# A change to a kernel

A Trainium2 kernel in Tile. Each change is traced through the code before it is run; then its result is given, and at the end why.

## The inputs

From the reference program:

~~~python
D_MODEL = 1024
BATCH = 1
SEQ = 1024
DEPTH = 1
MIX_WIDTH = D_MODEL
HG_HEADS = 4
HG_DK = 128
HG_DV = 128
HG_KEY_WIDTH = HG_HEADS * HG_DK
HG_VAL_WIDTH = HG_HEADS * HG_DV
HG_CHUNK = 64
ATT_HEADS = 8
ATT_KV_HEADS = 2
ATT_GROUP = ATT_HEADS // ATT_KV_HEADS
ATT_HD = 64
ATT_Q_WIDTH = ATT_HEADS * ATT_HD
ATT_KV_WIDTH = ATT_KV_HEADS * ATT_HD
WINDOW = 128
ATT_BLOCK = 128
HG_COLS = 2 * HG_KEY_WIDTH + 2 * HG_VAL_WIDTH
ATT_COLS = ATT_Q_WIDTH + 2 * ATT_KV_WIDTH
IN_COLS = HG_COLS + ATT_COLS
D_FF = 2816
CONV_W = 3
EPS = 1e-6
POOL_WINDOWS = (2, 4, 8, 16)
N_POOL_GROUPS = len(POOL_WINDOWS)
POOL_GROUP_DIM = D_MODEL // 8
POOL_W = N_POOL_GROUPS * POOL_GROUP_DIM
FOX_HEADS = 8
FOX_HEAD_DIM = 64
FOX_W = FOX_HEADS * FOX_HEAD_DIM
Q_BLOCK = 128
OFF_POOL = 0
OFF_Q = OFF_POOL + POOL_W
OFF_K = OFF_Q + FOX_W
OFF_V = OFF_K + FOX_W
OFF_F = OFF_V + FOX_W
OFF_GP = OFF_F + FOX_HEADS
OFF_GF = OFF_GP + D_MODEL
IN_W = OFF_GF + D_MODEL
N_MEM = 256
X_HEADS = 4
def setup_inputs(seed=0):
    out = dict(first_inputs(seed))
    for name, value in second_inputs(seed + 1).items():
        if name != "x":
            out[name + "_2"] = value
    return out
def setup_inputs(seed=0):
    import zlib
    import numpy as np
    out = dict(_drawn_inputs(seed))
    spreads = {}
    factors = {'b_attn': 3.208,
     'hg_norm_w': 4.715,
     'sinks': 8.0,
     'norm_ffn_w': 3.562,
     'conv_b': 4.933,
     'conv_b_2': 8.0}
    for name, (base, spread) in spreads.items():
        noise = np.random.default_rng([zlib.crc32(name.encode()), seed]).standard_normal(out[name].shape)
        drawn = base * np.exp(spread * noise) if base else spread * noise
        out[name] = __import__('jax').numpy.asarray(drawn.astype(out[name].dtype))
    for name, factor in factors.items():
        out[name] = (out[name] * factor).astype(out[name].dtype)
    return out
~~~

## The kernel

This version passes the check below. Parts that the changes do not touch are left out, as marked.

~~~python
from contextlib import ExitStack
import numpy as np
import concourse.bass as bass
import concourse.tile as tile
from concourse import mybir
F32 = mybir.dt.float32
F32R = mybir.dt.float32r
BF16 = mybir.dt.bfloat16
U8 = mybir.dt.uint8
AF = mybir.ActivationFunctionType
ALU = mybir.AluOpType
AX = mybir.AxisListType
# ... lines 13 to 16 left out
DFF = 2816
NFF = DFF // P
# ... lines 19 to 30 left out
def shape_constants():
    ident = np.eye(P, dtype=np.float32)
    q = np.arange(P)[:, None]
    kk = np.arange(2 * P)[None, :]
    dist = q + P - kk
    band = np.where((dist >= 0) & (dist < P), 0.0, NEG).astype(np.float32)
    causal = np.where(np.arange(P)[None, :] <= q, 0.0, NEG).astype(np.float32)
    reset = np.ones((P, 512), np.float32)
    reset[:, ::P] = 0.0
    cnt = np.zeros((P, 4, 16), np.float32)
    for g, w in enumerate((2, 4, 8, 16)):
        cnt[:, g, :] = (1.0 / np.minimum(np.arange(16) + 1, w)).astype(np.float32)
    f = np.concatenate([ident, band, causal, reset, cnt.reshape(P, 64)], axis=1)
    masks = []
    s = np.arange(P)
    for half in LEVELS:
        seg = s // (2 * half)
        first = (s % (2 * half)) < half
        m = np.zeros((P, 64), np.float32)
        for c in range(64):
            m[:, c] = (seg == c // half) & first
        masks.append(m)
    masks.append(np.eye(P, dtype=np.float32))
    return np.ascontiguousarray(f), np.ascontiguousarray(np.concatenate(masks, axis=1))
CF_ID, CF_BAND, CF_CAUS, CF_RST, CF_CNT = 0, 128, 384, 512, 1024
CF_N = 1088
PAIRED = (0, 1, 2, 4, 5, 3, 6, 7)
HEAD, NPAIR, TAIL = 2, 8, 4
GATES = (range(0, 3), range(3, 7), range(7, 10), range(10, 16))
class Build:
    def __init__(self, ctx, tc, A, dbg=None):
        self.tc, self.nc, self.A, self.ctx = tc, tc.nc, A, ctx
        self.dbg = dbg or {}
        self.PE, self.V, self.ACT, self.SP = tc.nc.tensor, tc.nc.vector, tc.nc.scalar, tc.nc.sync
        self.units = []
        self.n_load = self.n_split = self.n_take = 0
        self.raw = {}
        self.hl = {}
        self.n_hl = 5
        self.n_raw = 4
        self.SA = 1
        self.n_any = 0
        self.wd = {}
        self.hid_done = [0, 0]
    def unit(self, shape, src, dest=None, ready=None, pair=False):
        self.units.append(dict(shape=shape, src=src, dest=dest, ready=ready, pair=pair))
    def unit_b(self, ap, c0, pair=False):
        self.unit((8, P), lambda t: [(t, ap[:, c0:c0 + P].rearrange("(k p) c -> p k c", p=P))], pair=pair)
    def unit_a(self, ap, k0, c0, nk=2, nc_=512, dest=None):
        self.unit(
            (nk, nc_),
            lambda t: [(t, ap[k0 * P:(k0 + nk) * P, c0:c0 + nc_].rearrange("(k p) c -> p k c", p=P))],
            dest,
        )
    def pump(self):
        while True:
            self.loads()
            if self.n_split >= min(self.n_load, self.n_take + self.SA):
                return
            u = self.units[self.n_split]
            a, c = u["shape"]
            if u["pair"]:
                return
            if u["dest"] is not None:
                name, i = u["dest"]
                if not hasattr(self, name):
                    return
                hi, lo = getattr(self, name)(i)
            else:
                hi, lo = self.hl_tile(a, c)
            self.split(hi, lo, self.raw.pop(self.n_split))
            self.hl[self.n_split] = (hi, lo)
            self.n_split += 1
    def hl_tile(self, a, c):
        hl = self.hl_p.tile([P, 2, a, c], F32R, tag="hl", name="hl")
        return hl[:, 0], hl[:, 1]
    def split(self, hi, lo, t):
        if len(hi.shape) == 4:
            t = t.rearrange("p (c k) t -> p c k t", c=2)
        self.ACT.copy(hi, t)
        self.V.tensor_tensor(out=lo, in0=t, in1=hi.bitcast(F32), op=ALU.subtract)
    def take_pair(self):
        V = self.V
# ... lines 114 to 124 stand in the diff
        x = self.hl_tile(8, P)
        self.split(*x, r1)
        op.update(S1=part(x, lo4), A22=part(x, hi4))
        s2 = self.nrm.tile([P, 4, P], F32, tag="gbc", name="s2", bufs=2)
        sub(s2, r1[:, hi4], r0[:, lo4])
        op["S2"] = self.hl_tile(4, P)
        self.split(*op["S2"], s2)
        sub(r0[:, hi4], r0[:, hi4], s2)
# ... lines 133 to 142 stand in the diff
            if u["ready"] is not None and not u["ready"]():
                return
            a, c = u["shape"]
            t = self.raw_p.tile([P, a, c], F32, tag="raw", name="raw")
            for dst, src in u["src"](t):
                self.SP.dma_start(out=dst, in_=src)
            self.raw[self.n_load] = t
            self.n_load += 1
    def take(self, n=1, ahead=None):
        self.SA = n
        self.pump()
        assert self.n_split >= self.n_take + n, "unit isn't ready"
        r = [self.hl.pop(self.n_take + i) for i in range(n)]
        self.n_take += n
        self.SA = self.n_hl - n if ahead is None else ahead
        self.pump()
        return r[0] if n == 1 else r
    def mm3(self, ps, lhs, rhs, start, stop):
        self.PE.matmul(ps, lhs[0], rhs[0], start=start, stop=False)
        self.PE.matmul(ps, lhs[0], rhs[1], start=False, stop=False)
        self.PE.matmul(ps, lhs[1], rhs[0], start=False, stop=stop)
    def ps(self, name="mm"):
        return self.psm.tile([P, 512], F32, tag="mm", name=name, bufs=3)
    def ps_any(self):
        self.n_any += 1
        return (self.ps, self.pa, self.ps, self.po, self.ps, self.pa)[self.n_any % 6]()
    def pa(self):
        return self.psx.tile([P, 512], F32, tag="pa", name="pa")
    def po(self):
        return self.psm.tile([P, 512], F32, tag="po", name="po", bufs=1)
    def pt(self):
        return self.psx.tile([P, 512], F32, tag="pt", name="pt")
    def form_b(self, hl, rhs, evac, kts=range(8), halves=(0, 1), col=slice(None)):
        for half in halves:
            ps = self.ps()
            kl = list(kts)
            for i, kt in enumerate(kl):
                self.mm3(ps, (hl[0][:, kt, col], hl[1][:, kt, col]), rhs(kt, half), i == 0, i == len(kl) - 1)
            evac(half, ps)
            yield 650.0 * len(kl)
    def rstd(self, ss, n, scale, w, ss2=None):
        G = self.nc.gpsimd
        t = n.tile([P, 4], F32, tag="rt", name="rt")[:, :w]
        y = n.tile([P, 4], F32, tag="ry", name="ry")[:, :w]
        if ss2 is not None:
            G.tensor_tensor(out=ss, in0=ss, in1=ss2, op=ALU.add)
        G.tensor_scalar(out=t, in0=ss, scalar1=scale, scalar2=EPS, op0=ALU.mult, op1=ALU.add)
        G.tensor_tensor(out=y, in0=t, in1=self.mhalf[:, :w], op=ALU.pow)
        return y
    def gvec(self, name, row=0):
        t = self.nrm.tile([P, D], F32, tag="gbc", name="gbc", bufs=2)
        a = self.A[name]
        a = a if len(a.shape) == 2 else a.rearrange("(o d) -> o d", o=1)
        self.SP.dma_start(out=t, in_=a[row:row + 1, :].to_broadcast([P, D]))
        return t
    def norm_a(self, src):
        junk = self.nrm.tile([P, D], BF16, tag="junk", name="junk", bufs=1)
        ss = self.nrm.tile([P, 4], F32, tag="ss", name="ss")
        self.ACT.activation(junk, src, AF.Square, accum_out=ss[:, 0:1])
        return src, self.rstd(ss[:, 0:1], self.nrm, 1.0 / D, 1)
    def norm_a2(self, pss):
        ss = self.nrm.tile([P, 4], F32, tag="ss", name="ss")
        for n, ps in enumerate(pss):
            junk = self.nrm.tile([P, D], BF16, tag="junk", name="junk", bufs=1)
            self.ACT.activation(junk[:, :512], ps, AF.Square, accum_out=ss[:, n:n + 1])
        return pss, self.rstd(ss[:, 0:1], self.nrm, 1.0 / D, 1, ss[:, 1:2])
    def norm_b(self, n, g, out=None):
        src, inv = n
        if out is None:
            out = self.nrm.tile([P, D], F32, tag="xt", name="xt", bufs=2)
        parts = [(src, slice(0, D))] if not isinstance(src, list) else [(p, slice(512 * i, 512 * i + 512)) for i, p in enumerate(src)]
        for p, sl in parts:
            self.V.scalar_tensor_tensor(out=out[:, sl], in0=p, scalar=inv, in1=g[:, sl], op0=ALU.mult, op1=ALU.mult)
        return out
    def stages(self, fs, g=None, lag=0, sink=None, order=range(NT)):
        vals, wait = {}, []
        act = [None, None]
        def fm():
            tt, n = wait.pop(0)
            if sink:
# ... lines 223 to 227 left out
        def cb(at, first=None):
# ... lines 229 to 232 left out
            for i, f in reversed(list(enumerate(fs))):
                if 0 <= at - i < NT:
                    tt = order[at - i]
                    vals[at - i] = f(tt, vals.get(at - i))
                    if g is not None and i == len(fs) - 1:
                        wait.append((tt, vals[at - i]))
# ... lines 239 to 244 left out
    def to_fm(self, xt, hl, t0, n=P):
        for g in range(2):
            pt = self.pa() if g else self.pt()
# ... lines 248 to 252 left out
            self.ACT.copy(hi, v)
# ... lines 254 to 274 left out
    def form_a(self, hls, lhs, evac, tts=range(NT), nk=2, bank=None):
        n = len(hls) * nk
        for tt in tts:
            ps = (bank or self.ps)()
# ... lines 279 to 282 left out
            yield 650.0 * n
# ... lines 284 to 289 left out
        self.raw_p = ctx.enter_context(tc.tile_pool(name="raw", bufs=self.n_raw))
        self.hl_p = ctx.enter_context(tc.tile_pool(name="hl", bufs=self.n_hl))
# ... lines 292 to 294 left out
        self.psm = ctx.enter_context(tc.tile_pool(name="psm", bufs=4, space=bass.MemoryType.PSUM))
        self.psx = ctx.enter_context(tc.tile_pool(name="psx", bufs=2, space=bass.MemoryType.PSUM))
# ... lines 297 to 308 left out
            self.nrm = self.nrm_es.enter_context(self.tc.tile_pool(name="nrm", bufs=10))
# ... lines 310 to 314 left out
    def merge(self, main, side, ratio):
        m = s = 0.0
        m_on = s_on = True
        while m_on or s_on:
            if m_on and (not s_on or s >= m * ratio):
                try:
                    m += next(main)
                except StopIteration:
                    m_on = False
            else:
                try:
                    s += next(side)
                except StopIteration:
                    s_on = False
    def setup(self):
# ... lines 330 to 357 left out
        self.hid_d = [dr(f"hid{i}_d", [NFF, P, S]) for i in range(2)]
# ... lines 359 to 425 left out
    def plan(self):
# ... lines 427 to 439 left out
        for j in range(4):
            def src(t, j=j):
                r = []
                for kv in range(2):
                    c0 = 2048 + kv * 256 + j * 64
                    r.append((t[:, :, kv * 64:kv * 64 + 64], w_in[:, c0:c0 + 64].rearrange("(k p) c -> p k c", p=P)))
# ... lines 446 to 459 left out
        for n in range(2):
            for k in range(2):
                def src(t, n=n, k=k):
                    r = []
                    for kv in range(2):
                        r0 = 512 + kv * 256 + 2 * k * 64
                        r.append((
# ... lines 467 to 494 left out
            self.unit(
                (8, P),
                lambda t, i=i: [
                    (t[:, 0:4, :], wp[:, i * P:(i + 1) * P].rearrange("(k p) c -> p k c", p=P)),
                    (t[:, 4:8, :], wf[:, i * P:(i + 1) * P].rearrange("(k p) c -> p k c", p=P)),
                ],
            )
        wm = A["w_mix_out_2"][0]
        for n in range(2):
            for k in range(4):
                self.unit_a(wm, 2 * k, 512 * n, dest=("wres", k) if n else None)
        wq = A["w_xq_2"][0]
        for i in range(4):
            self.unit_b(wq, P * i)
        wx = A["w_xo_2"][0]
        for n in range(2):
            for k in range(2):
                self.unit_a(wx, 2 * k, 512 * n)
        self.ffn_units(A["w_up_2"][0], 0, A["w_up_2"][0], DFF, A["w_down_2"][0], 1)
    def ffn_units(self, wg, g0, wu, u0, wd, n):
        for i in range(NFF // 2):
            for w, c0 in ((wg, g0), (wu, u0)):
                for j in range(2):
                    self.unit_b(w, c0 + P * (2 * i + j), pair=True)
        self.wd[n] = wd
        for k0, m, dest in ((0, HEAD, False), (NFF - TAIL, TAIL, True)):
            for i in range(k0, k0 + m):
                self.unit((1, S), lambda t, i=i: [(t[:, 0, :], wd[i * P:(i + 1) * P, :])])
            for i in range(k0, k0 + m):
                self.unit(
                    (1, S), lambda t, i=i: [(t[:, 0, :], self.hid_d[n][i])], dest=("hid_tile", i) if dest else None,
                    ready=lambda i=i: self.hid_done[n] > i,
                )
    def ffn_enter(self, old):
        self.ta_es = ExitStack()
        ta = self.ta_es.enter_context(self.tc.tile_pool(name="ta", bufs=1))
        self.arena = self.act_p.tile([P, 8, S], F32, tag="act", name="arena")
        self.n_arena = 6
        t = ta.tile([P, 3, 4, 2, 4, P], F32R, name="ta")
        self.B = dict(
            B11=t[:, 0], B21=t[:, 1], T1=t[:, 2], T4=old[:, 0:4], B22=old[:, 4:8],
        )
    def ffn_sink(self, tt, xt):
        ACT, V, B = self.ACT, self.V, self.B
        s = tt % 4
        raw = self.arena[:, 0:4, :].rearrange("p a (b k c) -> p (a b) k c", b=2, k=4)
        rb = raw[:, s], raw[:, 4 + s]
        def put(name, v, s=s):
            hi, lo = B[name][:, s, 0], B[name][:, s, 1]
            ACT.copy(hi, v)
            V.tensor_tensor(out=lo, in0=v, in1=hi.bitcast(F32), op=ALU.subtract)
        pts = []
        for g in range(2):
            pt = self.pa() if g else self.pt()
            for k in range(4):
                self.PE.transpose(pt[:, k * P:(k + 1) * P], xt[:, (4 * g + k) * P:(4 * g + k + 1) * P], self.ident)
            v = pt.rearrange("p (k t) -> p k t", k=4)
            pts.append(v)
            if tt < 4:
                put(("B11", "B21")[g], v)
                ACT.copy(rb[g], v)
        if tt >= 4:
            t1 = xt.rearrange("p (a k c) -> p a k c", a=2, k=4)
            t3 = self.arena[:, 4:6, :].rearrange("p a (b k c) -> p (a b) k c", b=2, k=4)
            sub = lambda o, a, b: V.tensor_tensor(out=o, in0=a, in1=b, op=ALU.subtract)
            sub(t1[:, 0], pts[0], rb[0])
            put("T1", t1[:, 0])
            ACT.copy(t1[:, 1], pts[0])
            sub(t3[:, s], pts[1], t1[:, 1])
            put("B22", pts[1])
            V.tensor_tensor(out=rb[0], in0=t3[:, s], in1=rb[0], op=ALU.add)
            sub(rb[1], rb[1], rb[0])
            put("T4", rb[1])
            if tt == NT - 1:
                for name, v in (("T2", raw), ("T3", t3)):
                    B[name] = self.hs_p.tile([P, 4, 2, 4, P], F32R, tag="hs", name=name)
                    for i in range(4):
                        put(name, v[:, i], i)
    def ffn_up(self, n, conv_w, conv_b, fn, conv_u, nff):
        ACT, V, SP = self.ACT, self.V, self.SP
# ... lines 575 to 583 stand in the diff
                    kt == 0, kt == 3,
                )
            return ps
# ... lines 587 to 605 stand in the diff
            c = slot()
            ACT.activation(c, z, AF.Identity, scale=w[2], bias=conv_b[:, i:i + 1])
            for sh in (1, 2):
# ... lines 609 to 619 stand in the diff
                    gs[k] = conv(z[k], i + k)
                    ACT.activation(gs[k], gs[k], fn)
                else:
                    u = conv(z[k], nff // 2 + i + k) if conv_u else z[k]
                    V.tensor_tensor(out=gs[k], in0=u, in1=gs[k], op=ALU.mult)
                    SP.dma_start(out=self.hid_d[n][i + k], in_=gs[k])
                    self.hid_done[n] = i + k + 1
    def ffn_down(self, n, acc, before, cb, res=None):
        ACT, V, SP, wd, hid = self.ACT, self.V, self.SP, self.wd[n], self.hid_d[n]
        self.ta_es.close()
        es = ExitStack()
        up = es.enter_context(self.tc.tile_pool(name="ua", bufs=1))
        ua = up.tile([P, 4, 6, 512], F32, name="ua")
        ub = [self.act_p.tile([P, 16, 512], F32, tag="act", name="ub") for _ in range(2)]
        pl = [t[:, 6 * i:6 * i + 6, :] for t in ub for i in range(2)] + [ua[:, i] for i in range(4)]
        tmp = ub[0][:, 12:16, :]
        h0, h1 = slice(0, 512), slice(512, 1024)
        def rows(ap, kt, nk=1):
            return ap[kt * P:(kt + nk) * P]
        def load(k, j):
            t, kb = pl[j], HEAD + 2 * j
            if k == 0:
                SP.dma_start(out=t[:, 0:2, :], in_=rows(wd, kb, 2)[:, h1].rearrange("(k p) c -> p k c", p=P))
                SP.dma_start(out=t[:, 3:5, :].rearrange("p a c -> p (a c)"), in_=hid[kb + 1])
            elif k == 1:
                SP.dma_start(out=t[:, 2, :], in_=rows(wd, kb + 1)[:, h0])
                SP.dma_start(out=t[:, 5, :], in_=hid[kb][:, h1])
            else:
                SP.dma_start(out=t[:, 2, :], in_=rows(wd, kb)[:, h0])
                SP.dma_start(out=t[:, 3, :], in_=hid[kb][:, h0])
        def sub(t, o, a, b, op=ALU.subtract):
            V.tensor_tensor(out=t[:, o, :], in0=t[:, a, :], in1=t[:, b, :], op=op)
        def operands(i, t):
            if i == 0:
                sub(t, 1, 1, 0, ALU.add)
                sub(t, 4, 4, 3)
            elif i == 2:
                sub(t, 1, 1, 2)
                sub(t, 4, 5, 4)
            elif i == 3:
                sub(t, 2, 0, 1)
                sub(t, 3, 4, 3)
            elif i == 5:
                sub(t, 4, 3, 4)
            elif i == 6:
                sub(t, 1, 2, 1)
            p, q = ((1, 4), (2, 3), (1, 4), (2, 3), (2, 3), (0, 4), (1, 5))[i]
            hl = self.hl_tile(2, 512)
            self.split(*hl, t[:, p:q + 1:q - p, :])
            return hl
        add = lambda o, a, b: V.tensor_tensor(out=o, in0=a, in1=b, op=ALU.add)
        def evac(i, s, ps):
            c11, c21 = acc(s)[:, h0], acc(s)[:, h1]
            c12, c22 = acc(4 + s)[:, h0], acc(4 + s)[:, h1]
            t = tmp[:, s]
            if i == 0:
                add(c12, ps, c12)
                add(c22, ps, c22)
            elif i == 1:
                ACT.copy(t, ps)
                add(c11, ps, c11)
            elif i == 2:
                add(t, ps, t)
                add(c12, t, c12)
            elif i == 3:
                add(t, ps, t)
                add(c21, t, c21)
                add(c22, t, c22)
            else:
                c = (c11, c21, c12)[i - 4]
                add(c, ps, c)
        def plain(nk, hd, w, evac, cb):
            for tt in range(NT):
                for nn in range(2):
                    ps = self.ps_any()
                    for k in range(nk):
                        lhs = tuple(x[:, 0, tt * P:(tt + 1) * P] for x in hd[k])
                        r = tuple(x[:, 0, nn * 512:(nn + 1) * 512] for x in w[k])
                        self.mm3(ps, lhs, r, k == 0, k == nk - 1)
                    evac(acc(tt)[:, nn * 512:(nn + 1) * 512], ps)
# ... lines 700 to 704 left out
        plain(HEAD, u[HEAD:], u[:HEAD], ACT.copy, lambda tt: None)
        if res is not None:
            for tt in range(NT):
                x = self.nrm.tile([P, D], F32, tag="xt", name="x", bufs=2)
                SP.dma_start(out=x, in_=rows(res, tt))
                V.tensor_tensor(out=acc(tt), in0=acc(tt), in1=x, op=ALU.add)
        for i in range(7):
            banks = [f() for f in ((self.ps, self.ps, self.ps, self.po) if i % 2 == 0 else (self.pa, self.pa, self.pt, self.pt))]
# ... lines 713 to 731 left out
    def block1(self):
# ... lines 733 to 783 left out
        def ev_v(tt, ps):
            t = ev.tile([P, 512], F32, tag="ev", name="ev")
            ACT.copy(t, ps)
# ... lines 787 to 795 left out
        def att():
            yield from self.form_a(self.take(4), lhs, ev_gate)
            for j in range(4):
# ... lines 799 to 803 left out
                yield from self.form_b(hl, rhs, evq)
            ba = self.v["b_attn"]
            def evk(half, ps):
                sl = slice(half * 512, half * 512 + 512)
                for a in range(2):
# ... lines 809 to 812 left out
                    ACT.copy(ak[a][o, sl], hi.bitcast(F32))
            yield from self.form_b(self.take(), rhs, evk)
            def evv(half, ps):
# ... lines 816 to 820 left out
                ACT.copy(av[:, half * 4:half * 4 + 4, :], pt.rearrange("p (i d) -> p i d", i=4))
            yield from self.form_b(self.take(), rhs, evv)
        vals = self.form_a(self.take(4), lhs, ev_v)
        next(vals)
        next(vals)
        def main():
            yield from vals
            yield from att()
# ... lines 829 to 841 left out
        def wout(t, cb=None):
# ... lines 843 to 846 left out
            for at, tt in enumerate(PAIRED if cb else range(NT)):
                for n in range(2):
# ... lines 849 to 851 left out
                    yield from self.form_a(hls_[2 * n:2 * n + 2], lhs_, evw, tts=(tt,))
# ... lines 853 to 864 left out
        self.ffn_up(0, self.v["conv_w"], self.v["conv_b"], AF.Silu, False, NFF)
# ... lines 866 to 870 left out
    def hgrn(self, hg, kg, bg, S_st, scT):
        ACT, V, SP, PE = self.ACT, self.V, self.SP, self.PE
        H = range(4)
        st = {}
        def load(c):
# ... lines 876 to 881 left out
            st[c] = dict(q=q, v=v, k=kg[:, :, sl], b=bg[:, :, sl])
        def prep_state(c):
            d = st[c]
# ... lines 885 to 896 left out
        def prep_level(c, l):
            d = st[c]
# ... lines 899 to 911 left out
        def scores(c, l):
            d = st[c]
            half = LEVELS[l]
            ns = 64 // half
            x = d.pop(("x", l))
            pa = self.pa()
            if half >= 32:
                for i in range(ns):
                    r = slice(i * 2 * half, i * 2 * half + half)
                    t = slice(r.stop, r.stop + half)
                    for h in H:
                        PE.matmul(pa[r, h * half:(h + 1) * half], x[:, h, r], x[:, h, t], start=True, stop=True)
                    ACT.copy(scT[r, :, t], pa[r, :4 * half].rearrange("p (h t) -> p h t", h=4))
                return
            for h in H:
                t = x[:, h, :].rearrange("p (s w r) -> p s w r", s=ns, w=2)[:, :, 1, :]
                for i in range(2):
                    r = slice(64 * i, 64 * i + 64)
                    PE.matmul(pa[r, h * 32:h * 32 + 32], x[:, h, r], t[:, ns // 2 * i:ns // 2 * (i + 1), :], start=True, stop=True)
            for i in range(2):
# ... lines 932 to 934 left out
                V.copy_predicated(out=o, mask=m, data=pa[r, :128].rearrange("p (h s r) -> p h s r", h=4, s=ns // 2))
        def diag(c):
            d = st[c]
            pa = self.pa()
            for i in range(2):
                r = slice(64 * i, 64 * i + 64)
                for h in H:
                    PE.matmul(pa[r, h * 64:h * 64 + 64], d["k"][:, h, r], d["q"][:, h, r], start=True, stop=True)
            for i in range(2):
                r = slice(64 * i, 64 * i + 64)
                V.copy_predicated(
                    out=scT[r, :, r], mask=self.dmask[r, None, r].to_broadcast([64, 4, 64]),
                    data=pa[r, :256].rearrange("p (h t) -> p h t", h=4),
                )
        def keys_tm(c):
            d = st[c]
# ... lines 951 to 954 left out
            ACT.copy(t, pt.rearrange("p (h t) -> p h t", h=4))
            d["kT"] = t
        def state(c):
            d = st[c]
            pa = self.pa()
            for h in H:
                PE.matmul(pa[:, h * P:(h + 1) * P], d["kT"][:, h, :], d["v"][:, h, :], start=True, stop=True)
            new, old = S_st[:, (c + 1) % 2], S_st[:, c % 2]
            if c == 0:
                V.tensor_copy(new, pa.rearrange("p (h t) -> p h t", h=4))
            else:
                for h in H:
                    V.scalar_tensor_tensor(out=new[:, h, :], in0=old[:, h, :], scalar=d["dec"][:, h, :], in1=pa[:, h * P:(h + 1) * P], op0=ALU.mult, op1=ALU.add)
        def outputs(c):
            d = st[c]
            pa = self.po()
            for h in H:
                o = pa[:, h * P:(h + 1) * P]
# ... lines 973 to 976 left out
            ACT.copy(o, pa.rearrange("p (h d) -> p h d", h=4))
            d["o"] = o
        def finish(c):
            d = st[c]
# ... lines 981 to 990 left out
        def finish2(c):
            d = st[c]
# ... lines 993 to 995 left out
        def store(c, direct=None):
            d = st.pop(c)
# ... lines 998 to 1001 left out
            if direct is not None:
                hi, lo = direct[:, 0], direct[:, 1]
                ACT.copy(hi, v)
                V.tensor_tensor(out=lo, in0=v, in1=hi.bitcast(F32), op=ALU.subtract)
                return
            t = hg.tile([P, 4, P], F32, tag="of", name="of", bufs=1)
            ACT.copy(t, v)
# ... lines 1009 to 1012 left out
        yield 0.0
        prep_level(0, 1)
        yield 0.0
        for c in range(NT):
            if c + 1 < NT:
                load(c + 1)
            for l in range(7):
# ... lines 1020 to 1025 left out
                elif l in (1, 4) and "r" in st.get(e, ()):
                    finish2(e)
                elif l in (2, 5) and "r" in st.get(e, ()):
# ... lines 1029 to 1032 left out
                yield 880.0
# ... lines 1034 to 1037 left out
            yield 1300.0
# ... lines 1039 to 1042 left out
            yield 2600.0
        for e in range(ended[0], NT):
            while e not in self.gates_done:
                yield 100.0
# ... lines 1047 to 1051 left out
    def swa(self, sw, ak, av, mix):
        ACT, V, SP, PE = self.ACT, self.V, self.SP, self.PE
        st = {}
        def load(n):
# ... lines 1056 to 1058 left out
            for a in range(2):
                r, o = slice(64 * a, 64 * a + 64), slice(64 - 64 * a, 128 - 64 * a)
                q = sw.tile([P, 4, P], F32R, tag=f"qs{a}", name="qs")
                ACT.copy(q[r], t[r])
                V.tensor_tensor(out=q[o], in0=t[r], in1=q[r].bitcast(F32), op=ALU.subtract)
                qs.append(q)
            return qs
        def scores(n, kv):
            if kv == 0:
                st["q", n] = load(n)
            q = st["q", n][kv]
# ... lines 1070 to 1075 left out
            for jj in range(2):
                pa = self.pa()
                for j2 in range(2):
                    j = jj * 2 + j2
                    o = pa[:, j2 * 256:j2 * 256 + nk]
                    PE.matmul(o, q[:, j, :], ak[kv][:, k0:k0 + nk], start=True, stop=False)
                    PE.matmul(o, q[r, j, :], ak[2][r, k0:k0 + nk], start=False, stop=True)
                for j2 in range(2):
                    j = jj * 2 + j2
                    V.tensor_tensor_reduce(
                        out=p[:, j, :nk], in0=pa[:, j2 * 256:j2 * 256 + nk], in1=self.band[:, 2 * P - nk:], scale=1.0,
# ... lines 1087 to 1098 left out
            st["p", n, kv] = (p, nk)
        def turn(n, kv):
            p, nk = st.pop(("p", n, kv))
            ts = []
            for kb_ in range(nk // P):
# ... lines 1104 to 1107 left out
                if kb_ == 0:
                    ACT.copy(t, pt)
                else:
                    V.tensor_copy(t, pt)
                ts.append(t)
            st["t", n, kv] = ts
        def pv(n):
            ts = [st.pop(("t", n, kv)) for kv in range(2)]
            pa = self.po()
            k0 = max(0, n - 1)
            nb = len(ts[0])
            for i in range(nb):
                for kv in range(2):
                    r = slice(kv * 64, kv * 64 + 64)
                    PE.matmul(pa[r, :], av[:, k0 + i, r], ts[kv][i], start=i == 0, stop=i == nb - 1)
            o = pa.rearrange("p (j t) -> p j t", j=4)
            hi, lo = mix[:, n, 0], mix[:, n, 1]
            ACT.copy(hi, o)
# ... lines 1126 to 1128 left out
        for i in range(N + 3):
            if i < N:
                scores(*steps[i])
                yield 900.0
            if 1 <= i <= N:
                turn(*steps[i - 1])
                yield 900.0
            if i >= 3 and i % 2 == 1:
                pv((i - 3) // 2)
                yield 2000.0
    def end1(self):
# ... lines 1140 to 1142 left out
        def before():
# ... lines 1144 to 1146 left out
                m = self.nrm.tile([P, D], F32, tag="xt", name="mem", bufs=2)
# ... lines 1148 to 1153 left out
            g1.append(self.gvec("final_norm_w"))
            g2.append(self.gvec("mix_pre_g_2"))
# ... lines 1156 to 1162 left out
        def cb(tt):
            if not cbs:
                c, self.flush2, self.act2 = self.stages([lambda tt, _: self.norm_a(self.h(tt)), s1], g2[0], 0)
                cbs.append(c)
            cbs[0](tt)
        return before, cb
    def block2(self):
# ... lines 1170 to 1196 left out
        def pool_mix(g):
            for half in range(2):
                sl = slice(half * 512, half * 512 + 512)
                ps = self.pa()
# ... lines 1201 to 1204 left out
        for g in range(4):
            ua[g] = p1.tile([P, S], F32, tag="u", name="u")
            def evu(half, ps, g=g):
                ACT.copy(ua[g][:, half * 512:half * 512 + 512], ps)
# ... lines 1209 to 1237 left out
        def evv(tt, ps):
            v = ps.rearrange("p (h d) -> p h d", h=8)
            hi, lo = vs[:, tt, :, 0:64], vs[:, tt, :, 64:128]
            ACT.copy(hi, v)
# ... lines 1242 to 1244 left out
        slots = [0]
# ... lines 1246 to 1249 left out
        def pair(i):
# ... lines 1251 to 1260 left out
            def evk(half, ps):
                sl = slice(half * 512, half * 512 + 512)
                for a in range(2):
                    hi = ks[a][R[a], sl]
                    ACT.copy(hi, ps[R[a]])
                    V.tensor_tensor(out=kl[R[a], sl], in0=ps[R[a]], in1=hi.bitcast(F32), op=ALU.subtract)
                    ACT.copy(ks[a][R[1 - a], sl], ps[R[a]])
            yield from self.form_b(self.take(), rhs, evq)
            yield from self.form_b(self.take(), rhs, evk)
            st_qk[i] = qs, ks, kl
        st_qk = {}
        def gates(js):
            for i in js:
                def evg(half, ps, i=i):
                    t = fx.tile([P, 512], F32, tag="ge", name="ge")
                    ACT.copy(t, ps)
                    ACT.dma_start(out=self.gates_d[i][:, half * 512:half * 512 + 512], in_=t)
                yield from self.form_b(self.take(), rhs, evg)
        self.drain(pair(0))
        for i in range(4):
            def main(i=i):
                yield from gates(GATES[i])
                if i < 3:
                    yield from pair(i + 1)
            self.merge(main(), self.fox(fx, st_qk.pop(i), vs, i), 0.55)
# ... lines 1286 to 1299 left out
        for n in range(16 + LAG):
            i, half = n // 2, n % 2
            if n < 16:
# ... lines 1303 to 1307 left out
                for j in range(2):
# ... lines 1309 to 1311 left out
                    gg.append(t)
# ... lines 1313 to 1317 left out
            if n >= LAG:
                n -= LAG
                i, half = n // 2, n % 2
                def evf(half, ps, g=gs.pop(n), i=i):
# ... lines 1322 to 1324 left out
                    ACT.copy(hi, g[0])
# ... lines 1326 to 1346 left out
        self.ffn_up(1, self.v["conv_w_2"], self.v["conv_b_2"], AF.Gelu_apprx_tanh, True, 2 * NFF)
# ... lines 1348 to 1357 left out
        self.ffn_down(1, acc, lambda: gp.append(self.gvec("ffn_post_g_2")), cb)
        flush()
    def out_a(self, lhs, hls, nk, cb, order=range(NT)):
        n = len(hls) // 2
        for at, tt in enumerate(order):
            pss = []
            for i in range(2):
                bank = self.po if (2 * at + i) % 4 == 3 else self.ps
                self.drain(self.form_a(hls[i * n:(i + 1) * n], lhs, lambda tt, ps: pss.append(ps), tts=(tt,), nk=nk, bank=bank))
# ... lines 1367 to 1381 left out
    def kv_mem(self, p1):
        ACT = self.ACT
        mh = self.memh
        for i in range(4):
# ... lines 1386 to 1390 left out
            ACT.copy(t[:, :256], ps[:, :256])
            ACT.dma_start(out=self.km_d[i], in_=t[:, :256])
        hls = self.take(4)
        def ev(tt, ps):
            t = p1.tile([P, 512], F32, tag="kve", name="kve")
            ACT.copy(t, ps)
# ... lines 1397 to 1399 left out
    def fox(self, fx, qk, vs, i):
        ACT, V, SP, PE = self.ACT, self.V, self.SP, self.PE
        qs, ks, kl = qk
        st = {}
        def scores(hh, qb):
            if qb == 0:
                t = fx.tile([P, S], F32, tag="nc", name="nc", bufs=1)
                SP.dma_start(out=t, in_=self.nc_d[2 * i + hh:2 * i + hh + 1, :].to_broadcast([P, S]))
                st["nc", hh] = t
            ncb = st["nc", hh]
# ... lines 1410 to 1414 left out
            for b in range((nk + 511) // 512):
# ... lines 1416 to 1418 left out
                pa = self.pa()
                PE.matmul(pa[:, :n], qs[hh][:, qsl], ks[hh][:, sl], start=True, stop=False)
                PE.matmul(pa[:, :n], qs[hh][r, qsl], kl[r, sl], start=False, stop=not diag)
                if diag:
                    PE.matmul(pa[:, n - P:n], self.identb, self.causb, start=False, stop=True)
                V.tensor_tensor_reduce(
                    out=p[:, sl], in0=pa[:, :n], in1=ncb[:, sl], scale=1.0,
# ... lines 1426 to 1432 left out
            st["p", hh, qb] = p
        def out(hh, g):
            ps = [st.pop(("p", hh, 2 * g + j)) for j in range(2)]
            po = self.po()
            nb = 2 * g + 2
            for c in range(g + 1):
# ... lines 1439 to 1441 left out
                for kb in (2 * c, 2 * c + 1):
                    js = (0, 1) if kb < nb - 1 else (1,)
                    cols.append((kb, w, js[0] * P))
# ... lines 1445 to 1448 left out
                ACT.copy(t[:, 0, :w], pt[:, :w])
                V.tensor_tensor(out=t[:, 1, :w], in0=pt[:, :w], in1=t[:, 0, :w].bitcast(F32), op=ALU.subtract)
                for kb, w0, o0 in cols:
                    n = 2 * P - o0
                    for a in range(2):
                        PE.matmul(
                            po[:, o0:2 * P], vs[:, kb, 2 * i + hh, :], t[:, a, w0:w0 + n],
                            start=kb == 0 and a == 0, stop=kb == nb - 1 and a == 1,
                        )
                yield 110.0 * (w // P) + 440.0
            r = slice(hh * 64, hh * 64 + 64)
            og = fx.tile([P, 2, 2 * P], F32, tag="og", name="og", bufs=1)
            ACT.copy(og[r, 0], po[64:128, :2 * P])
            V.tensor_tensor(out=og[r, 1], in0=po[0:64, :2 * P], in1=og[r, 0], op=ALU.add)
            SP.dma_start(out=self.br_d[4 + i][r, g * 2 * P:(g + 1) * 2 * P], in_=og[r, 1])
        steps = [(hh, g) for hh in range(2) for g in range(4)]
        for n in range(len(steps) + 1):
            if n < len(steps):
                hh, g = steps[n]
                for j in range(2):
                    scores(hh, 2 * g + j)
                    yield 110.0 * (2 * g + j + 1)
            if n:
                yield from out(*steps[n - 1])
    def cross(self, xa, act):
# ... lines 1474 to 1480 left out
        st = {}
        def scores(h, half):
            p = xa.tile([P, 4, 256], F32, tag="p", name="p")
            m = xa.tile([P, 2, 4], F32, tag="m", name="m")
            for a in range(2):
                pa = self.pa()
                for b in range(2):
                    t0 = half * 512 + (2 * a + b) * P
                    PE.matmul(pa[:, b * 256:b * 256 + 256], q[:, h, t0:t0 + P], km[:, h, :], start=True, stop=True)
                V.tensor_reduce(out=m[:, 0, 2 * a:2 * a + 2], in_=pa.rearrange("p (b k) -> p b k", b=2), op=ALU.max, axis=AX.X, negate=True)
                for b in range(2):
                    j = 2 * a + b
                    ACT.activation(p[:, j, :], pa[:, b * 256:b * 256 + 256], AF.Exp, bias=m[:, 0, j:j + 1], accum_out=m[:, 1, j:j + 1])
            st["p", h, half] = p, m
        def turn(h, half):
            p, m = st.pop(("p", h, half))
# ... lines 1497 to 1500 left out
            for b in range(2):
# ... lines 1502 to 1506 left out
                else:
                    ACT.copy(t[:, b, :], pt)
            st["t", h, half] = t
        def pv(h, half):
            t = st.pop(("t", h, half))
            if "o" not in st:
                st["o"] = self.tiled()
            po = self.po()
            for b in range(2):
                PE.matmul(po, vm[:, b, h * P:(h + 1) * P], t[:, b, :], start=b == 0, stop=b == 1)
            hi, lo = (st["o"][:, 4 * half:4 * half + 4, a, h, :] for a in range(2))
            po = po.rearrange("p (s t) -> p s t", s=4)
            ACT.copy(hi, po)
            V.tensor_tensor(out=lo, in0=po, in1=hi.bitcast(F32), op=ALU.subtract)
# ... lines 1521 to 1534 left out
        return st["o"]
# ... lines 1536 to 1553 left out
~~~

## The check

Each version is built for the chip and then run in the instruction-level simulator with its race detector on. The run must end, and the outputs must be finite and agree with the reference within bounds. A version can fail by a data race, a semaphore race, a deadlock, NaN or inf, wrong values, a read of memory that it has not written, or a refusal by the build. The simulator fills memory that was never written with NaN and refuses most reads of bytes that still belong to an earlier tile. Tile gives a tile its slot at its first write; tiles of one tag take their slots in the order in which the code first writes them, while other ready work may be reordered; a deadlock over slots is found when the kernel is built.

## Change 1, to the kernel above

~~~diff
--- before.py
+++ after.py
@@ -114,11 +114,14 @@
         self.loads()
         assert self.n_split == self.n_take and self.n_load >= self.n_take + 2 and self.units[self.n_take]["pair"]
         r0, r1 = (self.raw.pop(self.n_take + i) for i in range(2))
+        self.n_take += 2
+        self.n_split += 2
         lo4, hi4 = slice(0, 4), slice(4, 8)
         part = lambda hl, sl: (hl[0][:, sl, :], hl[1][:, sl, :])
         x = self.hl_tile(8, P)
         self.split(*x, r0)
         op = dict(A11=part(x, lo4), A12=part(x, hi4))
+        yield op
         sub = lambda o, a, b: V.tensor_tensor(out=o, in0=a, in1=b, op=ALU.subtract)
         sub(r0[:, lo4], r0[:, lo4], r1[:, lo4])
         V.tensor_tensor(out=r1[:, lo4], in0=r1[:, lo4], in1=r1[:, hi4], op=ALU.add)
@@ -133,10 +136,8 @@
         x = self.hl_tile(8, P)
         self.split(*x, r0)
         op.update(S3=part(x, lo4), S4=part(x, hi4))
-        self.n_take += 2
-        self.n_split += 2
         self.loads()
-        return op
+        yield
     def loads(self):
         while self.n_load < min(len(self.units), self.n_split + self.n_raw):
             u = self.units[self.n_load]
@@ -575,9 +576,9 @@
         def slot():
             self.n_arena += 1
             return self.arena[:, (self.n_arena - 1) % 8, :]
-        def prod(op, b):
+        def prod(op, b, bank=None):
             b = self.B[b]
-            ps = self.ps_any()
+            ps = (bank or self.ps_any)()
             for kt in range(4):
                 self.mm3(
                     ps, (op[0][:, kt, :], op[1][:, kt, :]), (b[:, :, 0, kt, :], b[:, :, 1, kt, :]),
@@ -587,19 +588,23 @@
         def add(o, ps, z):
             V.tensor_tensor(out=o, in0=ps, in1=z, op=ALU.add)
         h0, h1 = slice(0, 512), slice(512, 1024)
-        def products(op):
+        def begin(bank=(None, None)):
+            g = self.take_pair()
+            op = next(g)
             z0, z1 = slot(), slot()
+            ACT.copy(z0[:, h0], prod(op["A11"], "B11", bank[0]))
+            return g, op, prod(op["A12"], "B21", bank[1]), z0, z1
+        def products(st, bank=(None,) * 5):
+            g, op, p2, z0, z1 = st
             c11, c12, c21, c22 = z0[:, h0], z0[:, h1], z1[:, h0], z1[:, h1]
-            ACT.copy(c11, prod(op["A11"], "B11"))
-            p2 = prod(op["A12"], "B21")
-            p5 = prod(op["S1"], "T1")
-            add(c12, prod(op["S2"], "T2"), c11)
+            p5 = prod(op["S1"], "T1", bank[0])
+            add(c12, prod(op["S2"], "T2", bank[1]), c11)
             add(c11, p2, c11)
-            add(c21, prod(op["S3"], "T3"), c12)
+            add(c21, prod(op["S3"], "T3", bank[2]), c12)
             add(c12, p5, c12)
             add(c22, p5, c21)
-            add(c21, prod(op["A22"], "T4"), c21)
-            add(c12, prod(op["S4"], "B22"), c12)
+            add(c21, prod(op["A22"], "T4", bank[3]), c21)
+            add(c12, prod(op["S4"], "B22", bank[4]), c12)
             return z0, z1
         def conv(z, i):
             w = [conv_w[:, w_ * nff + i:w_ * nff + i + 1] for w_ in range(3)]
@@ -609,11 +614,16 @@
                 V.scalar_tensor_tensor(out=c[:, sh:], in0=z[:, :S - sh], scalar=w[2 - sh], in1=c[:, sh:], op0=ALU.mult, op1=ALU.add)
             return c
         gs = {}
-        op = self.take_pair()
+        q = [begin((self.ps, self.ps)), begin((self.ps, self.po))]
+        next(q[0][0])
         for j in range(NFF):
-            z = products(op)
-            if j + 1 < NFF:
-                op = self.take_pair()
+            st = q.pop(0)
+            z = products(st, *([(self.ps, self.pa, self.pa, self.ps, self.ps)] if j < 2 else []))
+            if q:
+                next(q[0][0])
+            elif j + 1 < NFF:
+                q.append(begin())
+                next(q[0][0])
             i = j // 2 * 2
             for k in range(2):
                 if j % 2 == 0:
~~~

### Trace

1. The hunks in order.
 - `take_pair`: the counters `n_take`/`n_split` move up to just after the raw pop. The function becomes a generator: `yield op` after the A11/A12 split (one `hl` tile), then the S1/A22, S2, S3/S4 part (three `hl` tiles, one `gbc` tile) and a closing `yield`. Tags `raw` (4 slots), `hl` (5), `gbc` (2).
 - `prod`: optional `bank`, PSUM tags mm (3), po (1), pa (2), pt (2).
 - `begin`/`products`: slots, A11·B11 and A12·B21 move into `begin`; five bank choices go to `products`.
 - Loop: two begins ahead, then one begin per trip. Touches `arena` (8 slots, start 6), `raw`, `hl`, PSUM.

2. Generator mechanics. `op = next(g)` returns the dict; the second half does `op.update(S1=..., A22=...)`, `op["S2"] = ...` and `op.update(S3=..., S4=...)` on the same dict. `products` reads S1, S2, S3, A22, S4. Pair 0's second half is run by `next(q[0][0])` before the loop. Pair 1's is run at j=0 under `if q:`. Pairs 2 onward run `begin()` and `next` together. The final `yield` prevents StopIteration. The key names are in place before each read.

3. Trip count. j=0 pops pair 0 and leaves q with pair 1. j=1 pops pair 1, q is empty, 2 < 22, so pair 2 begins. j=2 consumes pair 2 and begins pair 3. j=20 begins pair 21. j=21 has neither branch. That gives 22 pairs, matching NFF, and gate/up alternation still follows unit order: two pair units per (w, i).

4. Counters and raw loads. Count units from the first pair unit. Begin 0: `loads()` reaches 4, R0 and R1 are popped, n_split=2. Begin 1: `loads()` runs while `n_load < 2 + 4`, so R4 and R5 are loaded while R0 and R1 still have readers later in the code. Then R2 and R3 are popped and n_split=4. The assertion `n_split == n_take` holds at both.
 Question: can R4, fifth tile of a four-slot tag, deadlock? R4's first write waits for a slot of R0 or R1, the last of them released after `sub(r0[:, hi4], r0[:, hi4], s2)` and the split of r0 in pair 0's second half. Those lines use V, ACT, `hl` and `gbc`, with no DMA on SP. Pair 1's first half reads R2, whose DMA is written ahead of R4. So even an SP queue held at R4 blocks nothing that R0's release needs.

5. The same question for R6 and R7. Pair 0's second half ends with `self.loads()` at n_split=4, so it loads to 8. R6 waits for a slot of R2 or R3, which are last read in pair 1's second half at j=0. That half needs `hl` slots from `products` of pair 0: PE, ACT and V only. The hid stores on SP come later in the code and no producer in the chain waits for them. Begin 2 has n_load 8 ≥ 4+2. From there its second half loads to 10, with R4 and R5 already fully used. The wait graph has no cycle.

6. `hl` slots. Sequence: #1 pair 0 A, #2 pair 1 A, #3 to #5 pair 0 S1/A22, S2, S3/S4. That is five tiles against `self.n_hl = 5`. Does anything ahead still hold one? The assertion `n_split == n_take` means no split-ahead unit is unconsumed, and consumers of earlier units precede this code. #6 to #8 (pair 1) come after `products` of pair 0, so the slots of #1 to #5 free. At j=1 #9 comes after all uses of #2 and #6 to #8. The steady state is four per pair. It fits.

7. `s2` in `gbc`: pair 0's and pair 1's are each read by `self.split(*op["S2"], s2)` and the sub into r0, within the same half. No `gvec` is interposed, so two slots suffice.

8. PSUM, first two pairs.
 - Begin 0: mm a (copied out), mm b held as p2. Begin 1: mm c (copied out), po held as p2.
 - `products` 0: p5 takes mm d in a's slot; S2 and S3 take pa. `add(c11, p2, c11)` frees b and `add(c22, p5, c21)` frees d, before or around A22 and S4 on mm. The most mm tiles held across another allocation are b and d, with the third slot c's, released by its ACT copy.
 - po is untouched until `products` 1 reads it, because neither bank tuple names po.
 The tuple has five entries, indexed 0 to 4; the list wrapper passes it as one argument.
 Each product has its own bank and its own `start`, so no accumulation group shares a bank; the Trainium skill's PSUM page makes clearing bank-wide, which is harmless here.

9. PSUM from j=2. `begin()` takes `ps_any` twice, then `products` five times: seven in the previous relative order. p2 spans p5 and S2; p5 spans S2 and S3. po appears once per six calls, so a po held for two later calls is never asked for again while held. pa recurs at indices 1 and 5, two slots. A held mm needs at most three among neighbours, where (ps, pa, ps, po, ps, pa) gives at most two in any three or four calls. The phase differs afterwards, but `plain` evacuates each bank at once.

10. Arena, first ffn. In pairs of slots on a ring of four (A=6,7; B=0,1; C=2,3; D=4,5): z0 A, z1 B, gs0 C, z2 D (begun at j=1), z3 A (begun at j=2), gs1 B, z4 C (begun at j=3), z5 D, gs2 A.
 Suspicion: does a begin before conv overwrite something live? At j=1 live are z1 B, gs0 C, new z2 D. At j=2 z2 is D, z3 takes A (z0 consumed by conv at j=0), gs1 takes B (z1 consumed at j=1). At j=3 z4 takes C, whose gs0 store was written at j=1; the DMA read is a tracked WAR. At j=20 the shape is that of j=2, and j=21 allocates no z. At most three of four are live.

11. Arena with `conv_u`: z0 A, z1 B, gs0 C, z2 D, u1 A, z3 B, gs1 C, z4 D, u3 A. At j=1 z1 B, gs0 C, z2 D and u1 A are all live: exactly eight slots, z0 being dead. At j=2 z3 overwrites B after u1 was formed and gs1 overwrites C after the multiply. At j=3 z4 overwrites D after conv of z2. The ring is full but never oversubscribed.

12. Early slot 0. z1 lies in arena 0 and 1, formerly `raw` scratch of the sink. Is it read later? The T2 puts read it at `tt == NT - 1`. The former code called `prod(op["S2"], "T2")` in the first trip with no callback between, so that dict key existed on entry to `ffn_up`; the puts precede these writes in code and the WAR is tracked. The copy into z1 waits for V work that does not need it.

13. hid readiness. `ready` looks at `hid_done[n] > i`, set after the store is written. Pair 21's closing `loads()` at j=20 reaches two wd and two hid units (0 and 1), long done. That is n_split 44 + 4 = 48, as before.

14. Operands. `ACT.copy(z0[:, h0], ...)` reads PSUM and writes F32 SBUF; the adds keep one PSUM input, the other SBUF. Values and rounding order are unchanged: c11 copy, then c12, c11, c21 and on.

15. Weighing. No fault emerged. The riskiest new access is R4's load beyond four live raw tiles; it closes because pair 0's second half, ending in `self.split(*x, r0)`, needs nothing from SP. The next is the completely full arena with `conv_u`, closed by z0 being consumed at j=0. The forecast is a pass.

Verdict before the run: it passes the check (chance of passing: 85 in 100).

### Result

The version passed the check.

## Why change 1 passed

A near version deadlocked:

~~~text
DeadlockException: Deadlock detected!
Tile ub_7651 (needed by I-7673, InstDMACopy from kernel.py::652) is waiting for a slot of tag 'act' of pool 'act' (bufs=2); all of that tag's slots are held by arena_4383, tiled_3282.
Tile x_7839 (needed by I-7840, InstDMACopy from kernel.py::719) is waiting for a slot of tag 'xt' of pool 'nrm' (bufs=2); all of that tag's slots are held by x_7833, x_7836.
Tile po_4982 (needed by I-4983, InstMatmult from kernel.py::162) is waiting for a slot of tag 'po' (without tag= or offset=, a tile's tag is its name) of pool 'psm' (bufs=1); all of that tag's slots are held by po_4923.
[cut]
~~~

From that version to this one:

~~~diff
--- before.py
+++ after.py
@@ -595,15 +595,15 @@
             ACT.copy(z0[:, h0], prod(op["A11"], "B11", bank[0]))
             return g, op, prod(op["A12"], "B21", bank[1]), z0, z1
-        def products(st):
+        def products(st, bank=(None,) * 5):
             g, op, p2, z0, z1 = st
             c11, c12, c21, c22 = z0[:, h0], z0[:, h1], z1[:, h0], z1[:, h1]
-            p5 = prod(op["S1"], "T1")
-            add(c12, prod(op["S2"], "T2"), c11)
+            p5 = prod(op["S1"], "T1", bank[0])
+            add(c12, prod(op["S2"], "T2", bank[1]), c11)
             add(c11, p2, c11)
-            add(c21, prod(op["S3"], "T3"), c12)
+            add(c21, prod(op["S3"], "T3", bank[2]), c12)
             add(c12, p5, c12)
             add(c22, p5, c21)
-            add(c21, prod(op["A22"], "T4"), c21)
-            add(c12, prod(op["S4"], "B22"), c12)
+            add(c21, prod(op["A22"], "T4", bank[3]), c21)
+            add(c12, prod(op["S4"], "B22", bank[4]), c12)
             return z0, z1
         def conv(z, i):
@@ -619,5 +619,5 @@
         for j in range(NFF):
             st = q.pop(0)
-            z = products(st)
+            z = products(st, *([(self.ps, self.pa, self.pa, self.ps, self.ps)] if j < 2 else []))
             if q:
                 next(q[0][0])
~~~

The place most likely to break is PSUM tag `po`, which has `bufs=1`. `begin((self.ps, self.po))` puts pair 1's A12·B21 product there. Its only reader is `add(c11, p2, c11)` in `products` of pair 1, written after all five products of pair 0 and after pair 1's own S1 and S2 products.

The near version sent those products to `ps_any`, whose cycle of six calls contains `self.po` once. Five calls for pair 0 and two for pair 1 precede the read. Seven consecutive calls cover every position, so `po` is requested while held, whatever `n_any` was on entry.

The message agrees: `po_4982`, needed by a matmul, waits for `po`, whose only slot is held by `po_4923`. Likely `po_4923` is pair 1's `p2`; the message does not name its reader. The `ub` and `x` waits likely follow from the stall.

The line that prevents this is `products(st, *([(self.ps, self.pa, self.pa, self.ps, self.ps)] if j < 2 else []))`. From pair 2 on, `p2` is held across only two further calls, too few for the cycle to return to `po`. The rule is Tile's slot rule given with the check, confirmed by the message; the counts come from the code.

On a chip. No chip run of this version is shown, and a pass in the simulator leaves that open.

The trace in hindsight. The forecast was right. Step 8 decided it: pair 1's `p2` stays in `po`, and "neither bank tuple names po" for the first two pairs. Step 9 closed the later pairs by the distance of six calls. Step 15 ranked R4's load as the riskiest access and did not name the `po` hold, which the near version shows was the tight place. Step 6 took the release of earlier `hl` tiles from code partly left out. The pass settles the doubts over the `hl` tiles, the early `raw` loads and the full arena, for the build and the simulator only.

To carry over. When a software pipeline keeps a PSUM result in a one-slot tag across another item's products, count every bank request written between its write and its read, rotating pickers included, and check that none asks for that tag.
